# A change to a kernel

A Trainium2 kernel in Tile for eight cores. Each change is traced through the code before it is run; then its result is given, and at the end why.

## The inputs

From the reference program:

~~~python
D_MODEL = 1024
BATCH = 1
SEQ = 1024
DEPTH = 1
D_MIX = D_MODEL
W_A = D_MIX // 2
HA_HEAD_DIM = 128
HA_HEADS = W_A // HA_HEAD_DIM
W_B = D_MIX - W_A
HB_HEAD_DIM = 64
HB_HEADS = W_B // HB_HEAD_DIM
HGRN_CHUNK = 64
DECAY_LORA = max(32, int(round(1.8 * W_B ** 0.5 / 32)) * 32)
AAA_LORA = max(32, int(round(1.8 * W_B ** 0.5 / 32)) * 32)
GATE_LORA = max(32, int(round(0.6 * W_B ** 0.8 / 32)) * 32)
N_HGRN_COLS = 4 * W_A
N_RWKV_COLS = 3 * W_B + DECAY_LORA + AAA_LORA + GATE_LORA
D_IN_PROJ = N_HGRN_COLS + N_RWKV_COLS
D_FF = ((8 * D_MODEL // 3 + 255) // 256) * 256
NORM_EPS = 1e-6
RWKV_GN_EPS = 64e-5
L2_EPS = 1e-12
kernel_name = 'hybrid_hgrn2_rwkv7_macaron'
_first_inputs = setup_float32
~~~

The reference program's inputs, by name, type and shape, before any split over the cores:

~~~text
x: bfloat16 [1, 1024, 1024]
ffn1_norm: bfloat16 [1, 1024]
ffn1_w_gate: bfloat16 [1, 1024, 2816]
ffn1_w_up: bfloat16 [1, 1024, 2816]
ffn1_w_down: bfloat16 [1, 2816, 1024]
mix_norm: bfloat16 [1, 1024]
w_in: bfloat16 [1, 1024, 3744]
hgrn_lb_logits: bfloat16 [2, 512]
hgrn_out_norm: bfloat16 [1, 512]
rwkv_shift_mu: bfloat16 [1, 1696]
rwkv_w0: bfloat16 [1, 512]
rwkv_w2: bfloat16 [1, 32, 512]
rwkv_a0: bfloat16 [1, 512]
rwkv_a2: bfloat16 [1, 32, 512]
rwkv_g2: bfloat16 [1, 96, 512]
rwkv_k_k: bfloat16 [1, 512]
rwkv_k_a: bfloat16 [1, 512]
rwkv_r_k: bfloat16 [1, 8, 64]
rwkv_gn_w: bfloat16 [1, 512]
rwkv_gn_b: bfloat16 [1, 512]
w_out: bfloat16 [1, 1024, 1024]
ffn2_norm: bfloat16 [1, 1024]
ffn2_w_gate: bfloat16 [1, 1024, 2816]
ffn2_w_up: bfloat16 [1, 1024, 2816]
ffn2_w_down: bfloat16 [1, 2816, 1024]
final_norm: bfloat16 [1024]
~~~

## The kernel

This version passes the check below. Parts that the changes do not touch are left out, as marked.

~~~python
from contextlib import ExitStack
import ml_dtypes
import numpy as np
import concourse.bass as bass
import concourse.tile as tile
from concourse import mybir
_N_CORES = 8
C3 = ("core_a", "core_b", "hbm")
BF = mybir.dt.bfloat16
F32 = mybir.dt.float32
AF = mybir.ActivationFunctionType
OP = mybir.AluOpType
G8 = [list(range(8))]
EM05 = 0.6065306597126334
def input_shard_spec() -> dict[str, tuple]:
    return {
        "x": (None, C3, None),
        "ffn1_w_gate": (None, None, C3),
        "ffn1_w_up": (None, None, C3),
        "ffn1_w_down": (None, C3, None),
        "hgrn_lb_logits": (None, ("core_a", "core_b")),
        "rwkv_w0": (None, C3),
        "rwkv_w2": (None, None, C3),
        "rwkv_a0": (None, C3),
        "rwkv_a2": (None, None, C3),
        "rwkv_k_k": (None, C3),
        "rwkv_k_a": (None, C3),
        "rwkv_r_k": (None, C3, None),
        "rwkv_gn_w": (None, C3),
        "rwkv_gn_b": (None, C3),
    }
def _tables():
    i = np.arange(128)
    same = (i[:, None] // 64) == (i[None, :] // 64)
    out = [np.eye(128), np.where(same, 1.0, 0.0)]
    c = np.arange(64)[None, :]
    sl = (i % 64)[:, None]
    for l in range(1, 7):
        b, h = 1 << l, 1 << (l - 1)
        m = (sl // b == c // b) & ((sl // h) % 2 == 0) & ((c // h) % 2 == 1)
        out.append(m.astype(np.float64))
    strict = (c > sl).astype(np.float64)
    incl = (c >= sl).astype(np.float64)
    tail = np.concatenate([strict, incl, strict, incl], axis=1)
    return np.concatenate(out + [tail], axis=1).astype(ml_dtypes.bfloat16)
def kernel(tc: tile.TileContext, ins: dict, outs: list) -> None:
    nc = tc.nc
    V, S, P, T = nc.vector, nc.scalar, nc.gpsimd, nc.tensor
    out = outs[0]
    def bc(ap, axis, n):
        a = ap.unsqueeze(axis)
        sh = list(a.shape)
        sh[axis] = n
        return a.to_broadcast(sh)
    pid_s = nc.sync.partition_id()
    pid_g = nc.gpsimd.partition_id()
    pid_v = nc.vector.partition_id()
    with (
        tc.sbuf_pool(name="W", bufs=1) as W,
        tc.psum_pool(name="PS", bufs=1) as pp,
    ):
        def bank():
            return pp.tile([128, 512], F32, name="b", tag="b", bufs=4)
        def hbank():
            return pp.tile([128, 512], F32, name="h", tag="h", bufs=2)
        def anybank(i):
            return hbank() if i % 3 == 2 else bank()
        tab_np = _tables()
        NT = tab_np.shape[1]
        tab = W.tile([128, NT], BF, name="tab")
        tab_d = nc.inline_tensor(tab_np, name="tabs")
        nc.scalar.dma_start(out=tab[:, 0:128], in_=tab_d[:, 0:128])
        ident = tab[:, 0:128]
        onesbd = tab[:, 128:256]
        mlT = [tab[:, 256 + 64 * k: 320 + 64 * k] for k in range(6)]
        msc = tab[:, 640:896]
        prow = W.tile([12, 128], BF, name="prow")
        nrow = W.tile([28, 128], BF, name="nrow")
        V.memset(prow[:], 0.0)
        w2f = W.tile([128, 128], BF, name="w2f")
        a2f = W.tile([128, 128], BF, name="a2f")
        P.memset(w2f[:], 0.0)
        P.memset(a2f[:], 0.0)
        def nrow_dma(eng, i, nm):
            eng.dma_start(out=nrow[8 * i:min(8 * i + 8, 28), :], in_=ins[nm].rearrange("o (k p) -> (o k) p", p=128))
        nrow_dma(nc.scalar, 0, "ffn1_norm")
        gcol = W.tile([128, 28], F32, name="gcol")
        nh = W.tile([128, 8], F32, name="nh")
        V.memset(nh[:], -0.5)
        x1 = W.tile([128, 1024], F32, name="x1")
        hall = W.tile([128, 8, 1032], BF, name="hall", tag="hall")
        P.memset(hall[:, :, 0:8], 0.0)
        hown = W.tile([128, 8, 136], BF, name="hown")
        wi_q = W.tile([128, 8, 128], BF, name="wi_q", tag="wi_q")
        wi_f = W.tile([128, 8, 128], BF, name="wi_f", tag="wi_f")
        wvi = W.tile([128, 8, 128], BF, name="wvi")
        wvm = W.tile([128, 8, 64], BF, name="wvm")
        muv = W.tile([128, 64], BF, name="muv")
        omv = W.tile([128, 64], F32, name="omv")
        wi_r = W.tile([128, 8, 64], BF, name="wi_r")
        wi_k = W.tile([128, 8, 64], BF, name="wi_k")
        wi_lo = W.tile([128, 8, 64], BF, name="wi_lo")
        wi_gl = W.tile([128, 8, 96], BF, name="wi_gl")
        g2 = W.tile([96, 512], BF, name="g2")
        wg2 = W.tile([128, 8, 2816], BF, name="wg2")
        wu2 = W.tile([128, 3, 2816], BF, name="wu2")
        oall = W.tile([128, 8, 128], BF, name="oall")
        orc = W.tile([128, 8, 128], BF, name="orc")
        ga = W.tile([128, 512], BF, name="ga")
        gb = W.tile([128, 512], BF, name="gb")
        small = W.tile([128, 64], F32, name="small")
        prm = W.tile([128, 24], F32, name="prm")
        rkb = W.tile([128, 1], BF, name="rkb")
        gnw = W.tile([128, 64], BF, name="gnw")
        gnb = W.tile([128, 64], BF, name="gnb")
        def rstd_of(dst, ss, n, scale, eps, scr):
            V.tensor_scalar(out=scr, in0=ss, scalar1=scale, scalar2=eps, op0=OP.mult, op1=OP.add)
            P.tensor_tensor(out=dst, in0=scr, in1=nh[:, 0:n], op=OP.pow)
        epc = W.tile([128, 4], F32, name="epc")
        for i, v in enumerate((1e-6, 64e-5, 1e-30, -0.6931471805599453)):
            V.memset(epc[:, i:i + 1], v)
        EPS = {1e-6: 0, 64e-5: 1}
        def rstd_act(dst, ss, scale, scr, eps=1e-6, after=None):
            with ExitStack() as es:
                if after is not None:
                    es.enter_context(tc.issue_after(after.ins))
                S.activation(out=scr, in_=ss, func=AF.Ln, scale=scale, bias=epc[:, EPS[eps]:EPS[eps] + 1])
                S.activation(out=dst, in_=scr, func=AF.Exp, scale=-0.5)
        wg2r = ins["ffn2_w_gate"].rearrange("o (k p) n -> p (o k) n", p=128)
        wu2r = ins["ffn2_w_up"].rearrange("o (k p) n -> p (o k) n", p=128)
        wd2r = ins["ffn2_w_down"].rearrange("o (k p) n -> p (o k) n", p=128)
        woutr = ins["w_out"].rearrange("o (k p) n -> p (o k) n", p=128)
        def wsl(c0, n, pid=None, step=0):
            a = ins["w_in"].rearrange("o (k p) n -> p (o k) n", p=128)
            if pid is None:
                return a[:, :, c0:c0 + n]
            return a[:, :, bass.ds(c0 + pid * step, n)]
        with tc.sbuf_pool(name="P1", bufs=1) as A:
            wg1 = A.tile([128, 8, 352], BF, name="wg1")
            wu1 = A.tile([128, 8, 352], BF, name="wu1")
            wd1 = A.tile([128, 3, 1024], BF, name="wd1")
            xo = A.tile([128, 1024], BF, name="xo")
            nc.sync.dma_start(out=xo[:], in_=ins["x"][0])
            nc.sync.dma_start(out=wg1[:], in_=ins["ffn1_w_gate"].rearrange("o (k p) n -> p (o k) n", p=128))
            nc.sync.dma_start(out=wu1[:], in_=ins["ffn1_w_up"].rearrange("o (k p) n -> p (o k) n", p=128))
            for i, nm in enumerate(("mix_norm", "ffn2_norm", "hgrn_out_norm")):
                nrow_dma(nc.sync, i + 1, nm)
            wi_ga = A.tile([128, 8, 512], BF, name="wi_ga")
            wdr = ins["ffn1_w_down"]
            def load(dst, src):
                corner = dst[0:1, 0, 0:1] if len(dst.shape) == 3 else dst[0:1, 0:1]
                V.memset(corner, 0.0)
                nc.sync.dma_start(out=dst, in_=src)
            def prefetch(step):
                if step == 0:
                    load(wd1[:, 0:2, :], wdr[0, 0:256, :].rearrange("(k p) n -> p k n", p=128))
                    load(wd1[0:96, 2, :], wdr[0, 256:352, :])
                    load(wi_ga[:], wsl(1536, 512))
                elif step == 1:
                    load(wi_k[:], wsl(2560, 64, pid_s, 64))
                    load(wi_r[:], wsl(2048, 64, pid_s, 64))
                    load(wvi[:, :, 0:64], wsl(3072, 64, pid_s, 64))
                    load(wi_lo[:], wsl(3584, 64))
                    load(wi_f[:], wsl(512, 128, pid_s // 2, 128))
                    load(wi_q[:], wsl(0, 128, pid_s // 2, 128))
                    load(wvi[:, :, 64:128], wsl(1024, 64, pid_s, 64))
                    load(wi_gl[:], wsl(3648, 96))
                    load(g2[:], ins["rwkv_g2"][0])
                elif step < 4:
                    q = step - 2
                    load(wg2[:, 2 * q:2 * q + 2, :], wg2r[:, 2 * q:2 * q + 2, :])
                elif step == 6:
                    for q in (2, 3):
                        load(wg2[:, 2 * q:2 * q + 2, :], wg2r[:, 2 * q:2 * q + 2, :])
                    load(wu2[:, 0:2, :], wu2r[:, 0:2, :])
                    load(wu2[:, 2, :], wu2r[:, 2, :])
            aT = A.tile([128, 3, 1024], BF, name="aT")
            dg = A.tile([128, 128], BF, name="dg")
            def gather(src, gcol0):
                with tc.collective(replica_groups=G8, shared_outs=[hall[:]], sems=2) as cc:
                    for hh in range(2):
                        ps = bank()
                        for k4 in range(4):
                            kd = 4 * hh + k4
                            T.matmul(ps[:, k4 * 128:(k4 + 1) * 128], src[:, kd * 128:(kd + 1) * 128], dg[:], start=True, stop=True)
                        ks = slice(4 * hh, 4 * hh + 4)
                        V.tensor_tensor(out=hown[:, ks, 8:136], in0=ps[:].rearrange("p (k t) -> p k t", k=4), in1=bc(gcol[:, gcol0 + 4 * hh:gcol0 + 4 + 4 * hh], 2, 128), op=OP.mult)
                        inc = cc.remote_dma_broadcast_einops(hall[:, ks, 8:1032], hown[:, ks, 8:136], remote_sem=cc.sems[hh], repeat="R P K F -> S P K (R F)")
                        cc.wait_inc(cc.sems[hh], inc, acquire=[hall[:, ks, :]])
            S.preload_act_table_set("natural_log_exp_and_others")
            jk = A.tile([128, 1024], BF, name="jk", tag="jk", bufs=2)
            S.activation(out=jk[:, 0:512], in_=xo[:, 0:512], func=AF.Square, accum_out=small[:, 0:1])
            V.scalar_tensor_tensor(out=jk[:, 512:1024], in0=xo[:, 512:1024], scalar=1.0, in1=xo[:, 512:1024], op0=OP.mult, op1=OP.mult, accum_out=small[:, 1:2])
            V.tensor_tensor(out=small[:, 2:3], in0=small[:, 0:1], in1=small[:, 1:2], op=OP.add)
            rstd_act(small[:, 4:5], small[:, 2:3], 1.0 / 1024, small[:, 3:4])
            dgi = V.tensor_scalar(out=dg[:], in0=ident, scalar1=small[:, 4:5], scalar2=None, op0=OP.mult)
            ps = bank()
            T.matmul(ps[:, 0:8], nrow[0:8, :], ident[0:8, 0:8], start=True, stop=True)
            with tc.issue_after(dgi.ins):
                V.tensor_copy(gcol[:, 0:8], ps[:, 0:8])
            gather(xo, 0)
            mu = ins["rwkv_shift_mu"]
            pdma = tc.keep_in_program_order(P.dma_start(out=prow[0:3, 0:64], in_=mu[0, 0:1536].rearrange("(c h n) -> c h n", c=3, h=8)[:, bass.ds(pid_g, 1), :].rearrange("c o n -> c (o n)")))
            with tc.issue_after(pdma.ins):
                P.dma_start(out=tab[:, 128:NT], in_=tab_d[:, 128:NT])
                P.dma_start(out=prow[9:11, :], in_=ins["hgrn_lb_logits"][:, :])
                for c, nm in ((3, "rwkv_w0"), (4, "rwkv_a0"), (5, "rwkv_k_k"), (6, "rwkv_k_a")):
# ... lines 208 to 211 left out
                for p in range(2):
                    sl = slice(64 * p, 64 * p + 64)
                    P.dma_start(out=w2f[64 * p:64 * p + 32, sl], in_=ins["rwkv_w2"][0])
                    P.dma_start(out=a2f[64 * p + 32:64 * p + 64, sl], in_=ins["rwkv_a2"][0])
                P.dma_start(out=muv[:], in_=mu[:, bass.ds(pid_g * 64 + 1024, 64)].to_broadcast([128, 64]))
                P.dma_start(out=gnw[:], in_=ins["rwkv_gn_w"][:, :].to_broadcast([128, 64]))
                P.dma_start(out=gnb[:], in_=ins["rwkv_gn_b"][:, :].to_broadcast([128, 64]))
            def gu(ps, w, m, h, kds):
                mm = 128 if m < 2 else 96
                for kd in kds:
                    T.matmul(ps[0:mm, :], w[:, kd, m * 128:m * 128 + mm], hall[:, kd, 8 + h * 512:520 + h * 512], start=(kd == 0), stop=(kd == 7))
            def glu(pg, pu, m, h):
                mm = 128 if m < 2 else 96
                sg = A.tile([128, 512], BF, name="sg", tag="sg", bufs=2)
                si = S.activation(out=sg[0:mm, :], in_=pg[0:mm, :], func=AF.Silu)
                gi = V.tensor_tensor(out=aT[0:mm, m, h * 512:(h + 1) * 512], in0=sg[0:mm, :], in1=pu[0:mm, :], op=OP.mult)
                with tc.issue_after(gi.ins):
                    prefetch(3 * h + m)
# ... lines 230 to 241 left out
            part = A.tile([128, 8, 1024], BF, name="part")
            recv = A.tile([128, 8, 1024], BF, name="recv")
# ... lines 244 to 264 left out
            PIECES = ((0, 512), (512, 256), (768, 256))
            ci = 0
            with tc.collective(replica_groups=G8, shared_outs=[recv[:]], sems=3) as cc:
                for pi, (c0, n) in enumerate(PIECES):
                    per = 512 // n
                    for t2 in range(8 // per):
# ... lines 271 to 280 left out
                        else:
                            V.tensor_copy(dst, src)
                    inc = cc.remote_dma_broadcast_einops(recv[:, :, c0:c0 + n], part[:, :, c0:c0 + n], remote_sem=cc.sems[pi], rearrange="R P S F -> S P R F")
                    cc.wait_inc(cc.sems[pi], inc, acquire=[recv[:, :, c0:c0 + n]])
            x1b = A.tile([128, 1024], BF, name="x1b")
            for pi, (c0, n) in enumerate(PIECES):
                cs = slice(c0, c0 + n)
                ps = bank()
                for r in range(8):
                    T.matmul(ps[:, 0:n], ident, recv[:, r, cs], start=(r == 0), stop=(r == 7))
                V.scalar_tensor_tensor(out=x1[:, cs], in0=ps[:, 0:n], scalar=0.5, in1=xo[:, cs], op0=OP.mult, op1=OP.add)
                jk = A.tile([128, 1024], BF, name="jk", tag="jk", bufs=2)
                S.activation(out=jk[:, 0:n], in_=x1[:, cs], func=AF.Square, accum_out=small[:, 32 + pi:33 + pi])
                V.tensor_copy(x1b[:, cs], x1[:, cs])
            V.tensor_reduce(out=small[:, 36:37], in_=small[:, 32:35], axis=mybir.AxisListType.X, op=OP.add)
            rstd_of(small[:, 38:39], small[:, 36:37], 1, 1.0 / 1024, 1e-6, small[:, 37:38])
            V.tensor_scalar(out=dg[:], in0=ident, scalar1=small[:, 38:39], scalar2=None, op0=OP.mult)
            gather(x1b, 8)
            ps = bank()
            for kd in range(8):
                T.matmul(ps[:], hown[:, kd, 8:136], wi_ga[:, kd, :], start=(kd == 0), stop=(kd == 7))
            tga = A.tile([128, 512], F32, name="tga")
# ... lines 303 to 305 left out
        with tc.sbuf_pool(name="M", bufs=1, reuse_waits="tile") as M:
            etag = {"lox": "e0", "rn": "e0", "lw": "e1", "cP": "e2", "DI": "e2", "eX": "eX2", "oa": "ysb", "osq": "yt"}
            flat = lambda t: t[:].rearrange("p j t -> p (j t)")
            def e32(nm, shape=(8, 64)):
                return M.tile([128] + list(shape), F32, name=nm, tag=etag.get(nm, nm))
            def b1(nm):
                return M.tile([128, 8, 64], BF, name=nm, tag=nm)
            def b2(nm, tag=None, bufs=1):
                return M.tile([128, 8, 128], BF, name=nm, tag=tag or nm, bufs=bufs)
            def behind(*insts):
                st = ExitStack()
                for i in insts:
                    st.enter_context(tc.issue_after(i.ins))
                return st
            def psl(p):
                return slice(64 * p, 64 * p + 64)
            rmask = M.tile([128, 16, 64], BF, name="rmask", tag="rmask")
            P.memset(rmask[:], 1.0)
            P.memset(rmask[:, :, 0:1], 0.0)
            id64 = M.tile([128, 64], F32, name="id64")
            id64b = M.tile([128, 64], BF, name="id64b")
# ... lines 327 to 329 left out
            SC = M.tile([128, 8, 4, 64], BF, name="SC", tag="SC")
            GS = [slice(0, 4), slice(4, 8)]
# ... lines 332 to 365 left out
            def vi_part(ps, g, kds, after, js=range(4)):
                for j4 in js:
                    t0 = 8 + 128 * (4 * g + j4)
                    for kd in kds:
                        with behind(after):
                            T.matmul(ps[:, j4 * 128:(j4 + 1) * 128], hall[:, kd, t0:t0 + 128], wvi[:, kd, :], start=(kd == 0), stop=False, skip_group_check=True)
                            m = T.matmul(ps[:, j4 * 128:j4 * 128 + 64], hall[:, kd, t0 - 1:t0 + 127], wvm[:, kd, :], start=False, stop=(kd == 7), skip_group_check=True)
                return m
            def mix(pss, c, dst):
                om = 15 if c == 8 else 12 + c
                tmp = M.tile([128, 8, 64], F32, name="mixt", tag="mixt", bufs=2)
                for half in range(2):
                    o = pss[half]
                    hs = slice(4 * half, 4 * half + 4)
                    S.activation(out=tmp[:, hs, :], in_=o[:, :, 1:65], func=AF.Copy, scale=prm[:, om:om + 1])
                    V.scalar_tensor_tensor(out=dst[:, hs, :], in0=o[:, :, 0:64], scalar=prm[:, c:c + 1], in1=tmp[:, hs, :], op0=OP.mult, op1=OP.add)
# ... lines 382 to 400 left out
            sq = M.tile([128, 512], BF, name="sq", tag="sq")
# ... lines 402 to 412 left out
            def proj_vi(g, after, ps=None):
                if ps is None:
                    ps = hbank()
                vi_part(ps, g, range(8), after)
                S.copy(vti[:, 4 * g:4 * g + 4, :], ps[:].rearrange("p (j t) -> p j t", j=4))
# ... lines 418 to 433 left out
            AR = M.tile([128, 8, 2, 64], BF, name="AR", tag="AR")
            bh, kh, bp, kp, rk2 = (b1(n) for n in ("bh", "kh", "bp", "kp", "rk2"))
            DI = e32("DI")
# ... lines 437 to 439 left out
            def mmc(stat, mov, js, n=64):
                ps = bank()
                for p in range(2):
                    sl = psl(p)
                    for q, j in enumerate(js):
                        lastmm[0] = T.matmul(ps[sl, q * n:(q + 1) * n], stat(sl, j), mov(sl, j), start=True, stop=True, skip_group_check=True)
                return ps[:, 0:n * len(js)].rearrange("p (j t) -> p j t", t=n)
            GJ = (range(0, 4), range(4, 8))
            J8 = range(8)
            def scores_rb():
                ps = mmc(lambda sl, j: bh[sl, j, :], lambda sl, j: AR[sl, j, 1, :], J8)
                V.tensor_tensor(out=SC[:, :, 1, :], in0=ps, in1=bc(msc4[:, 1], 1, 8), op=OP.mult)
            def scores_k(g):
                ps = mmc(lambda sl, j: kh[sl, j, :], lambda sl, j: AR[sl, j].rearrange("p a t -> p (a t)"), GJ[g], 128)
                V.tensor_tensor(out=SC[:, GS[g], 2:4, :], in0=ps.rearrange("p j (m t) -> p j m t", m=2), in1=bc(msc4[:, 2:4], 1, 4), op=OP.mult)
            def tokmaj(src, dst):
                S.copy(dst, mmc(src, lambda sl, j: id64b[sl, :], J8))
            def sq64(nm, tag=None, bufs=1):
                return M.tile([128, 8, 64], BF, name=nm, tag=tag or nm, bufs=bufs)
# ... lines 459 to 481 left out
            def proj(wt, half):
                ps = hbank()
                for kd in range(8):
                    with behind(ar):
                        T.matmul(ps[:], wt[:, kd, :], hall[:, kd, 8 + 512 * half:8 + 512 * half + 512], start=(kd == 0), stop=(kd == 7))
                return ps[:]
            hg = M.tile([128, 4, 16, 64], F32, name="hg", tag="hg")
            thf, lf, hb, qs = hg[:, 0], hg[:, 1], hg[:, 2], hg[:, 3]
            fl = lambda t: t.rearrange("p n t -> p (n t)")
            HSL = [slice(0, 8), slice(8, 16)]
# ... lines 492 to 495 left out
            RH = M.tile([128, 8, 2, 64], BF, name="RH", tag="kx")
            bpt, kpt = b1("bpt"), b1("kpt")
            cb = M.tile([128, 8], F32, name="cb")
# ... lines 499 to 506 left out
                    anc[l, "V"] = V.tensor_tensor(out=Xp[:, GS[g]], in0=px, in1=bc(id64b[:], 1, 4), op=OP.add)
# ... lines 508 to 526 left out
            for half in range(2):
                ps = proj(wi_q, half)
                tq = M.tile([128, 512], F32, name="tq", tag="mixt", bufs=2)
                with behind(elast):
                    tl = S.activation(out=tq[:], in_=ps, func=AF.Tanh, scale=0.5)
                V.scalar_tensor_tensor(out=fl(qs[:, HSL[half]]), in0=tq[:], scalar=1.0, in1=ps, op0=OP.add, op1=OP.mult)
            P.tensor_copy(hown[:, :, 7:8], hall[:, :, bass.ds(pid_g * 128 + 7, 1)])
            ps = hbank()
            for kd in range(8):
                with behind(ar):
                    T.matmul(ps[0:96, 0:129], wi_gl[:, kd, :], hown[:, kd, 7:136], start=(kd == 0), stop=(kd == 7))
            gl = M.tile([96, 128], F32, name="gl")
            glb = M.tile([96, 128], BF, name="glb")
# ... lines 540 to 559 left out
            UZ = M.tile([128, 8, 2, 64], BF, name="UZ", tag="rx")
# ... lines 561 to 564 left out
            MT, ST = b1("MT"), b1("ST")
            QT = sq64("QT", "asig")
            P.memset(ST[0:64, 0, :], 0.0)
            anc["M", "V"] = V.tensor_tensor(out=MT[:], in0=mmc(lambda sl, j: UZ[sl, j, 1], lambda sl, j: bpt[sl, j], J8), in1=DI[:], op=OP.add)
            pn = pp.tile([128, 2, 512], F32, name="pn", tag="pn", bufs=1)
# ... lines 570 to 594 left out
            with behind(pre2, anc[2, "A"], anc[2, "V"]):
                hex_ = M.tile([128, 3, 16], F32, name="hex")
                qh = M.tile([128, 16, 64], BF, name="qh", tag="qh")
                khh = M.tile([128, 16, 64], BF, name="khh", tag="khh")
                for hs in HSL:
                    S.activation(out=fl(lf[:, hs]), in_=fl(thf[:, hs]), func=AF.Ln, scale=prm[:, 20:21], bias=prm[:, 21:22])
                    S.activation(out=fl(thf[:, hs]), in_=fl(thf[:, hs]), func=AF.Identity, scale=prm[:, 19:20], bias=prm[:, 19:20])
            for h, (va, aa, vb) in enumerate(((anc[2, "V"], anc[4, "A"], anc[5, "V"]), (anc[4, "V"], anc["U", "A"], anc["M", "V"]))):
                hs = HSL[h]
                with behind(va):
                    V.tensor_tensor_scan(out=fl(hb[:, hs]), data0=rmask[:, hs].rearrange("p n t -> p (n t)"), data1=fl(lf[:, hs]), initial=0.0, op0=OP.mult, op1=OP.add)
                    V.tensor_copy(hex_[:, 0, hs], hb[:, hs, 32])
                    P.tensor_tensor(out=hb[:, hs], in0=hb[:, hs], in1=bc(hex_[:, 0, hs], 2, 64), op=OP.subtract)
                    P.tensor_copy(hex_[:, 2, hs], hb[:, hs, 63])
                    P.tensor_tensor(out=hex_[:, 1, hs], in0=hex_[:, 2, hs], in1=hex_[:, 0, hs], op=OP.add)
                with behind(aa, vb):
                    S.activation(out=fl(lf[:, hs]), in_=fl(hb[:, hs]), func=AF.Exp, scale=-1.0)
                    V.tensor_tensor(out=fl(khh[:, hs]), in0=fl(thf[:, hs]), in1=fl(lf[:, hs]), op=OP.mult)
                    S.activation(out=fl(hb[:, hs]), in_=fl(hb[:, hs]), func=AF.Exp)
                    V.scalar_tensor_tensor(out=fl(qh[:, hs]), in0=fl(qs[:, hs]), scalar=0.5, in1=fl(hb[:, hs]), op0=OP.mult, op1=OP.mult)
            with behind(anc["U", "A"]):
                S.activation(out=hex_[:], in_=hex_[:], func=AF.Exp)
            with behind(anc["U", "P"], anc["U", "A"]):
                ktm = b2("ktm")
                for g in range(2):
                    ps = hbank()
                    for j4 in range(4):
                        j = 4 * g + j4
                        T.matmul(ps[:, j4 * 128:(j4 + 1) * 128], khh[:, 2 * j:2 * j + 2, :].rearrange("p n t -> p (n t)"), ident, start=True, stop=True, skip_group_check=True)
                    S.copy(ktm[:, GS[g]], ps[:].rearrange("p (j t) -> p j t", j=4))
                SH = sq64("SH")
                P.memset(SH[:, :, 0:32], 0.0)
                ps = hbank()
                for j in range(8):
                    for p in range(2):
                        n = 2 * j + p
                        for sb in range(2):
                            r0 = 64 * p + 32 * sb
                            T.matmul(ps[r0:r0 + 32, j * 64 + 32 * sb:(j + 1) * 64], khh[:, n, 32 * sb:32 * sb + 32], qh[:, n, 32 * sb:64], start=True, stop=True, skip_group_check=True)
                psv = ps[:].rearrange("p (j t) -> p j t", j=8)
                V.tensor_tensor(out=SH[:, :, 32:64], in0=psv[:, :, 32:64], in1=bc(msc[:, 96:128], 1, 8), op=OP.mult)
                for rs in (slice(0, 32), slice(64, 96)):
                    V.tensor_tensor(out=SH[rs, :, 0:32], in0=psv[rs, :, 0:32], in1=bc(msc[rs, 64:96], 1, 8), op=OP.mult)
            with behind(anc["U", "A"], anc["Q", "V"]):
                us = hg[:, 0].rearrange("p a b -> p (a b)").rearrange("p (v n) -> p v n", n=16)
                dm = hg[:, 1].rearrange("p a b -> p (a b)").rearrange("p (v n) -> p v n", n=16)
                sc_ = hg[:, 3].rearrange("p a b -> p (a b)").rearrange("p (v n) -> p v n", n=16)
                P.tensor_copy(dm, bc(hex_[:, 1, :], 1, 64))
                P.memset(dm[:, :, 0:1], 0.0)
                for p in range(2):
                    sl = psl(p)
                    pu = (hbank, bank)[p]()
                    for j in range(8):
                        T.matmul(pu[:, j * 64:(j + 1) * 64], ktm[sl, j, :], vi[sl, j], start=True, stop=True, skip_group_check=True)
                    V.tensor_tensor(out=us[:, :, p:16:2].rearrange("p v j -> p j v"), in0=pu[:].rearrange("p (j v) -> p j v", j=8), in1=bc(hex_[:, 2, p:16:2], 2, 64), op=OP.mult)
                sp = M.tile([128, 16, 64], BF, name="sp", tag="sp")
                for v in (slice(0, 32), slice(32, 64)):
                    lastscan = V.tensor_tensor_scan(out=fl(sc_[:, v]), data0=fl(dm[:, v]), data1=fl(us[:, v]), initial=0.0, op0=OP.mult, op1=OP.add)
                    anc["S", "V"] = lastscan
                    P.tensor_tensor(out=sp[:, 1:16, v], in0=sc_[:, v, 0:15].rearrange("p v n -> p n v"), in1=bc(hex_[:, 0, 1:16], 2, 32), op=OP.mult)
                P.memset(sp[:, 0, :], 0.0)
            with behind(anc["Y", 1], anc["C", "A"]):
                po = hbank()
                for p in range(2):
                    sl = psl(p)
                    for j in range(8):
                        T.matmul(po[sl, j * 64:(j + 1) * 64], SH[sl, j, :], vi[sl, j], start=(j == 0), stop=False, skip_group_check=True)
                for p in range(2):
                    for j in range(8):
                        T.matmul(po[psl(p), j * 64:(j + 1) * 64], qh[:, 2 * j + p], sp[:, 2 * j + p], start=False, stop=True, skip_group_check=True)
                S.copy(oall[:, :, 0:64], po[:].rearrange("p (j t) -> p j t", j=8))
            ps = hbank()
            with behind(anc["U", "P"], anc["C", "A"]):
                T.matmul(ps[:], glb[:], g2[:], start=True, stop=True)
                S.copy(gb[:], ps[:])
            st = M.tile([128, 6, 8], F32, name="st")
            ysb = e32("ysb")
            ysq = M.tile([128, 2, 4, 64], F32, name="ysq", tag="sq")
            for g in range(2):
                gs = GS[g]
                yv = pys[g][:, 0:256].rearrange("p (j t) -> p j t", j=4)
                S.activation(out=ysq[:, g], in_=yv, func=AF.Square)
                with behind(anc["S", "V"]):
                    V.tensor_reduce(out=st[:, 0, gs], in_=yv, axis=mybir.AxisListType.X, op=OP.add)
                    V.scalar_tensor_tensor(out=st[:, 1, gs], in0=st[:, 0, gs], scalar=-1.0 / 64, in1=st[:, 0, gs], op0=OP.mult, op1=OP.mult)
                    V.tensor_reduce(out=st[:, 2, gs], in_=ysq[:, g], axis=mybir.AxisListType.X, op=OP.add)
                    V.tensor_tensor(out=st[:, 2, gs], in0=st[:, 2, gs], in1=st[:, 1, gs], op=OP.add)
                    rstd_act(st[:, 4, gs], st[:, 2, gs], 1.0 / 64, st[:, 3, gs], eps=64e-5, after=pre2)
                    V.scalar_tensor_tensor(out=ysb[:, gs], in0=bc(st[:, 0, gs], 2, 64), scalar=-1.0 / 64, in1=yv, op0=OP.mult, op1=OP.add)
                    V.tensor_tensor(out=ysb[:, gs], in0=ysb[:, gs], in1=bc(gnw[:], 1, 4), op=OP.mult)
                    V.tensor_tensor(out=ysb[:, gs], in0=ysb[:, gs], in1=bc(st[:, 4, gs], 2, 64), op=OP.mult)
                    anc["O", "V"] = V.tensor_tensor(out=oall[:, gs, 64:128], in0=ysb[:, gs], in1=bon[:, gs], op=OP.add)
            with tc.collective(replica_groups=G8, shared_outs=[orc[:]], sems=2) as cc:
                for a in range(2):
                    cs = slice(64 * a, 64 * a + 64)
                    inc = cc.remote_dma_broadcast_einops(orc[:, :, cs], oall[:, :, cs], remote_sem=cc.sems[a], rearrange="R P S F -> S P R F")
                    cc.wait_inc(cc.sems[a], inc, acquire=[orc[:, :, cs]])
            CH = 1024
            early = [(W, "wi_f", 1), (W, "wi_q", 1), (M, "eN", 1), (M, "k2", 1), (M, "mixt", 2), (M, "mixt", 2), (M, "eX2", 1), (M, "e0", 1), (M, "e1", 1)]
            wu = [[wu2[:, k, q * CH:min((q + 1) * CH, 2816)] for q in range(3)] for k in range(3)]
            hl = W.tile([128, 8256], BF, name="hl", tag="hall")
            for k in range(2):
                nc.sync.dma_start(out=hl[:, 2816 * k:2816 * k + 2816], in_=wu2r[:, 3 + k, :])
                wu.append([hl[:, 2816 * k + q * CH:2816 * k + min((q + 1) * CH, 2816)] for q in range(3)])
            for k in range(5, 8):
                row = []
                for q in range(3):
                    pl, tg, nb = early.pop(0)
                    n = min(CH, 2816 - q * CH)
                    t = pl.tile([128, CH], BF, name=f"wu{k}_{q}", tag=tg, bufs=nb)
                    nc.sync.dma_start(out=t[:, 0:n], in_=wu2r[:, k, q * CH:q * CH + n])
                    row.append(t[:, 0:n])
                wu.append(row)
            wo = []
            for k, (tg, nb) in enumerate([("eP", 1), ("eC", 1), ("kkr", 1), ("bt", 1), ("Xp", 2), ("Xp", 2), ("TT", 2), ("TT", 2)]):
                t = M.tile([128, CH], BF, name=f"wo{k}", tag=tg, bufs=nb)
                nc.sync.dma_start(out=t[:], in_=woutr[:, k, :])
                wo.append(t)
            oT = hl[:, 5632:6656].rearrange("p (k t) -> p k t", k=8)
            x2b = hl[:, 6656:7680]
            wd = []
            with behind(anc["O", "V"]):
                for k, (tg, nb) in enumerate([("RR", 2), ("RR", 2), ("kx", 1), ("rx", 1), ("asig", 1), ("e2", 1), ("AR", 1), ("rmask", 1), ("khh", 1), ("qh", 1), ("ktm", 1), ("SH", 1), ("sp", 1)]):
                    t = M.tile([128, CH], BF, name=f"wd{k}", tag=tg, bufs=nb)
                    load(t[:], wd2r[:, k, :])
                    wd.append(t)
                hgl = M.tile([128, 8192], BF, name="hgl", tag="hg")
                fng, oc = hgl[:, 6144:7168], hgl[:, 7168:8192]
                scl = M.tile([128, 4096], BF, name="scl", tag="SC")
                h3 = scl[:, 3072:4096].rearrange("p (k t) -> p k t", k=8)
                for k in range(13, 22):
                    t = hgl[:, CH * (k - 13):CH * (k - 12)] if k < 19 else scl[:, CH * (k - 19):CH * (k - 18)]
                    load(t, wd2r[:, k, :])
                    wd.append(t)
                load(fng, ins["final_norm"][:].unsqueeze(0).to_broadcast([128, 1024]))
            s2 = M.tile([128, 4, 8], F32, name="s2")
            oa, osq = e32("oa"), e32("osq")
            V.tensor_copy(oa[:], orc[:, :, 0:64])
            S.activation(out=flat(osq), in_=flat(oa), func=AF.Square)
            V.tensor_reduce(out=s2[:, 0, 0:4], in_=osq[:].rearrange("p (h b) v -> p h (b v)", b=2), axis=mybir.AxisListType.X, op=OP.add)
            rstd_act(s2[:, 2, 0:4], s2[:, 0, 0:4], 1.0 / 128, s2[:, 1, 0:4], after=pre2)
            for h in range(4):
                V.scalar_tensor_tensor(out=oc[:, 128 * h:128 * h + 128], in0=oa[:, 2 * h:2 * h + 2, :].rearrange("p b v -> p (b v)"), scalar=s2[:, 2, h:h + 1], in1=ga[:, 128 * h:128 * h + 128], op0=OP.mult, op1=OP.mult)
            V.tensor_tensor(out=oc[:, 512:1024].rearrange("p (r v) -> p r v", r=8), in0=orc[:, :, 64:128], in1=gb[:].rearrange("p (r v) -> p r v", r=8), op=OP.mult)
            for hh in range(2):
                ps = bank()
                for k4 in range(4):
                    kd = 4 * hh + k4
                    T.matmul(ps[:, k4 * 128:(k4 + 1) * 128], oc[:, kd * 128:(kd + 1) * 128], ident, start=True, stop=True)
                if hh == 0:
                    V.tensor_tensor(out=oT[:, 0:4, :], in0=ps[:].rearrange("p (k t) -> p k t", k=4), in1=bc(gcol[:, 24:28], 2, 128), op=OP.mult)
                else:
                    S.copy(oT[:, 4:8, :], ps[:].rearrange("p (k t) -> p k t", k=4))
            pw = [bank(), bank()]
            for kds in (range(4), range(4, 8)):
                for dh in range(2):
                    for kd in kds:
                        T.matmul(pw[dh][:], oT[:, kd, :], wo[kd][:, 512 * dh:512 * dh + 512], start=(kd == 0), stop=(kd == 7))
            for dh in range(2):
                ds = slice(512 * dh, 512 * dh + 512)
                V.tensor_tensor(out=x2b[:, ds], in0=pw[dh][:], in1=x1[:, ds], op=OP.add)
                V.tensor_tensor(out=x1[:, ds], in0=pw[dh][:], in1=x1[:, ds], op=OP.add)
                jb = hbank()
                S.activation(out=jb[:], in_=x1[:, ds], func=AF.Square, accum_out=small[:, 40 + dh:41 + dh])
            V.tensor_tensor(out=small[:, 42:43], in0=small[:, 40:41], in1=small[:, 41:42], op=OP.add)
            rstd_act(small[:, 44:45], small[:, 42:43], 1.0 / 1024, small[:, 43:44], after=pre2)
            rs2 = small[:, 44:45]
            for hh in range(2):
                ps = bank()
                for k4 in range(4):
                    kd = 4 * hh + k4
                    T.matmul(ps[:, k4 * 128:(k4 + 1) * 128], x2b[:, kd * 128:(kd + 1) * 128], ident, start=True, stop=True)
                V.tensor_tensor(out=h3[:, 4 * hh:4 * hh + 4, :], in0=ps[:].rearrange("p (k t) -> p k t", k=4), in1=bc(gcol[:, 16 + 4 * hh:20 + 4 * hh], 2, 128), op=OP.mult)
            K1 = ("lob", "lot", "bh", "kh", "bp", "kp", "rk2", "bpt", "kpt", "vti", "MT", "ST")
            a2T = []
            for c in range(6):
                n = 512 if c < 5 else 256
                pg, pu = bank(), bank()
                c0 = 512 * (c % 2)
                for kd in range(8):
                    T.matmul(pg[:, 0:n], h3[:, kd, :], wg2[:, kd, c * 512:c * 512 + n], start=(kd == 0), stop=(kd == 7))
                for kd in range(8):
                    T.matmul(pu[:, 0:n], h3[:, kd, :], wu[kd][c // 2][:, c0:c0 + n], start=(kd == 0), stop=(kd == 7))
                sg = M.tile([128, 512], F32, name="sg2", tag=("ysb", "yt")[c % 2])
                S.activation(out=sg[:, 0:n], in_=pg[:, 0:n], func=AF.Silu, scale=rs2)
                act = M.tile([128, 512], BF, name="act", tag=K1[2 * c])
                V.scalar_tensor_tensor(out=act[:, 0:n], in0=pu[:, 0:n], scalar=rs2, in1=sg[:, 0:n], op0=OP.mult, op1=OP.mult)
                ps = hbank()
                for q in range(n // 128):
                    T.matmul(ps[:, q * 128:(q + 1) * 128], act[:, q * 128:(q + 1) * 128], ident, start=True, stop=True)
                at = M.tile([128, 4, 128], BF, name="at", tag=K1[2 * c + 1])
                S.copy(at[:, 0:n // 128, :].rearrange("p k t -> p (k t)"), ps[:, 0:n])
                a2T += [at[:, q, :] for q in range(n // 128)]
            for dh in range(2):
                ds = slice(512 * dh, 512 * dh + 512)
                ps = bank()
                for k in range(22):
                    T.matmul(ps[:], a2T[k], wd[k][:, ds], start=(k == 0), stop=(k == 21))
                V.scalar_tensor_tensor(out=x1[:, ds], in0=ps[:], scalar=0.5, in1=x1[:, ds], op0=OP.mult, op1=OP.add)
                jb = hbank()
                S.activation(out=jb[:], in_=x1[:, ds], func=AF.Square, accum_out=small[:, 48 + dh:49 + dh])
            V.tensor_tensor(out=small[:, 50:51], in0=small[:, 48:49], in1=small[:, 49:50], op=OP.add)
            rstd_of(small[:, 52:53], small[:, 50:51], 1, 1.0 / 1024, 1e-6, small[:, 51:52])
            og = W.tile([128, 8, 1024], BF, name="og", tag="hall")
            outr = out.rearrange("b (r p) n -> p (b r) n", p=128)
            with tc.collective(replica_groups=G8, shared_outs=[og[:]], sems=2) as cc:
                for dh in range(2):
                    ds = slice(512 * dh, 512 * dh + 512)
                    V.scalar_tensor_tensor(out=oc[:, ds], in0=x1[:, ds], scalar=small[:, 52:53], in1=fng[:, ds], op0=OP.mult, op1=OP.mult)
                    inc = cc.remote_dma_broadcast_einops(og[:, :, ds], oc[:, ds], remote_sem=cc.sems[dh], repeat="R P F -> S P R F")
                    cc.wait_inc(cc.sems[dh], inc, acquire=[og[:, :, ds]])
            for dh in range(2):
                ds = slice(512 * dh, 512 * dh + 512)
                nc.sync.dma_start(out=outr[:, :, ds], in_=og[:, :, ds])
~~~

## The check

Each version is built for the chip and then run in the instruction-level simulator with its race detector on. The run must end, and the outputs must be finite and agree with the reference within bounds. A version can fail by a data race, a semaphore race, a deadlock, NaN or inf, wrong values, a read of memory that it has not written, or a refusal by the build. The simulator fills memory that was never written with NaN and refuses most reads of bytes that still belong to an earlier tile. Tile gives a tile its slot at its first write; tiles of one tag take their slots in the order in which the code first writes them, while other ready work may be reordered; a deadlock over slots is found when the kernel is built. The race detector takes semaphore waits and drains, with what follows from them, as order. Queue order serves between TensorE's matmuls and transposes, except in the row-tile case below; on another engine it does not order a compute instruction's write after an earlier compute instruction's read, whatever the distance. It also counts as data races, when nothing orders them, two engines on one PSUM bank and 32-partition quadrant, reads included; two matmuls from different row tiles of one tiling mode into one bank and quadrant; and two Pool instructions in which different Q7 cores both read or both write the same 16 partitions, the cores being counted from each operand's start partition. A wait on an engine's compute instruction covers its earlier compute instructions. Most reads of SBUF or PSUM bytes last written under another tensor's name are refused, padding included.

## Change 1, to the kernel above

~~~diff
--- before.py
+++ after.py
@@ -4,6 +4,7 @@
 import concourse.bass as bass
 import concourse.tile as tile
 from concourse import mybir
+from concourse.replica_groups import PhysicalAddress, get_dma_mask_from_physical, logical_to_physical_core_id
 _N_CORES = 8
 C3 = ("core_a", "core_b", "hbm")
 BF = mybir.dt.bfloat16
@@ -797,12 +798,22 @@
             rstd_of(small[:, 52:53], small[:, 50:51], 1, 1.0 / 1024, 1e-6, small[:, 51:52])
             og = W.tile([128, 8, 1024], BF, name="og", tag="hall")
             outr = out.rearrange("b (r p) n -> p (b r) n", p=128)
+            for dh in range(2):
+                ds = slice(512 * dh, 512 * dh + 512)
+                V.scalar_tensor_tensor(out=oc[:, ds], in0=x1[:, ds], scalar=small[:, 52:53], in1=fng[:, ds], op0=OP.mult, op1=OP.mult)
             with tc.collective(replica_groups=G8, shared_outs=[og[:]], sems=2) as cc:
-                for dh in range(2):
-                    ds = slice(512 * dh, 512 * dh + 512)
-                    V.scalar_tensor_tensor(out=oc[:, ds], in0=x1[:, ds], scalar=small[:, 52:53], in1=fng[:, ds], op0=OP.mult, op1=OP.mult)
-                    inc = cc.remote_dma_broadcast_einops(og[:, :, ds], oc[:, ds], remote_sem=cc.sems[dh], repeat="R P F -> S P R F")
-                    cc.wait_inc(cc.sems[dh], inc, acquire=[og[:, :, ds]])
+                for arm in tc.SwitchCoreId([mybir.EngineType.Pool], n=512):
+                    rank = arm.logical % 8
+                    base = arm.logical - rank
+                    phys = [logical_to_physical_core_id(base + q, arm.node_id_4) for q in range(8)]
+                    masks = [get_dma_mask_from_physical(p, phys[0]) for p in phys]
+                    root = PhysicalAddress.from_phys(phys[0], node_id=arm.node_id_4)
+                    for dh in range(2):
+                        ds = slice(512 * dh, 512 * dh + 512)
+                        cc.remote_dma(og[:, rank, ds], oc[:, ds], remote_sem=cc.sems[dh], pid=root.pnc, routing_id=root.rid, dma_engine_mask=masks[rank])
+                    if rank == 0:
+                        for dh in range(2):
+                            cc.wait_inc(cc.sems[dh], sum(m.bit_count() for m in masks), acquire=[og[:, :, 512 * dh:512 * dh + 512]])
             for dh in range(2):
                 ds = slice(512 * dh, 512 * dh + 512)
                 nc.sync.dma_start(out=outr[:, :, ds], in_=og[:, :, ds])
~~~

### Trace

1. Hunks, without judgement.
 - Import hunk: adds `PhysicalAddress`, `get_dma_mask_from_physical` and `logical_to_physical_core_id`. They are used at build time only.
 - Final block, first part: the two `V.scalar_tensor_tensor` writes of `oc[:, ds]` move out of the collective and in front of it. Operands are unchanged: `x1`, `small[:, 52:53]`, `fng`.
 - Final block, second part: two `remote_dma_broadcast_einops` with their two `wait_inc` become a per-core switch on Pool. It has `cc.remote_dma(og[:, rank, ds], oc[:, ds], ...)` twice per arm, and a `wait_inc` only under `if rank == 0`.
 - Unchanged after it: two `nc.sync.dma_start(out=outr[:, :, ds], in_=og[:, :, ds])`.
 - Touched: `og` (tag "hall", `[128, 8, 1024]` BF, 16384 bytes per partition), `oc` (in `hgl`), `cc.sems[0]` and `cc.sems[1]`. No PSUM bank and no new tile.

2. The moved Vector writes. `oc` is `hgl[:, 7168:8192]` and `fng` is `hgl[:, 6144:7168]`; they are disjoint.
 For dh=0 the write covers hgl columns 7168 to 7679, for dh=1 columns 7680 to 8191.
 The earlier readers of `oc` are the transposing matmuls `T.matmul(ps[...], oc[:, kd * 128:(kd + 1) * 128], ident, ...)`. Their result goes through `oT`, `pw`, `x1`, the squares and `small[:, 52:53]`, which is the scalar operand here. So the new write follows those reads through data.
 `fng` is loaded by `load(fng, ins["final_norm"]...)`, in the same tile and under the same name. All operands are SBUF, with one fp32 `[128, 1]` scalar, which VectorE takes. Nothing arises here; both halves are merely written before the first send.

3. Shapes of the send. `og[:, rank, ds]` is 128 × 512 and `oc[:, ds]` is 128 × 512, both BF. That is 1024 bytes per partition, with the partition in dim 0.
 - Rank 0, dh=0: columns 0 to 511 of row 0 of `og`.
 - Rank 3, dh=1: columns 512 to 1023 of row 3.
 - Rank 7, dh=1: columns 512 to 1023 of row 7.
 The sixteen regions are disjoint and together cover 8 × 1024 columns. Two senders therefore do not collide in one byte.

4. Where do the sends land? The arm computes `rank = arm.logical % 8`, `base = arm.logical - rank`, then `phys` for base to base+7, and `root = PhysicalAddress.from_phys(phys[0], ...)`.
 Every arm passes `pid=root.pnc, routing_id=root.rid`. For logical 0, 3 and 7, base is 0 and the destination is core 0 in all three.
 The removed call was `remote_dma_broadcast_einops(og[:, :, ds], oc[:, ds], ..., repeat="R P F -> S P R F")`, where S runs over all destinations. Before, each core received eight rows. Now core 0 receives eight rows and cores 1 to 7 receive none.

5. Semaphore count on the root. Core 0 waits for `sum(m.bit_count() for m in masks)` on `cc.sems[dh]`.
 Sender q uses `masks[rank]` with rank = q, so the sum takes each sender's mask once, if each engine in a mask posts one increment.
 The Trainium skill's page on DMA says that each participating engine's last descriptor makes a strongly ordered +1 write after that engine's data. A wait for the full total then means that all data landed.
 The two halves use two different semaphores, so the dh=1 sends cannot fill dh=0's count. The skill does not say how a remote send with an explicit mask counts, but the sum agrees with that model. No shortfall can be derived.

6. The waits removed. Before, every core executed `cc.wait_inc(cc.sems[0], ...)` and `cc.wait_inc(cc.sems[1], ...)`, each with an `acquire` of the half of `og`. Now ranks 1 to 7 execute neither.
 Would a core hang? Nobody increments `cc.sems` on cores 1 to 7, and nobody there waits on them, so no wait is left unsatisfied. On core 0 the eight senders supply both counts.
 Does the source stay valid? Nothing writes `oc` after the send, so there is no later overwrite to race with it.

7. Who reads `og` after that? The two output DMAs stand outside `for arm in tc.SwitchCoreId(...)` and outside any `rank == 0` test, so all eight cores issue them.
 Trip dh=0 reads `og[:, 0:8, 0:512]`; trip dh=1 reads `og[:, 0:8, 512:1024]`.
 - On core 0 all eight rows have arrived, and the acquire covers both halves.
 - On core 1, candidate writers of `og` are a local instruction or a remote send aimed at core 1. The arms contain only `cc.remote_dma` to the root, and core 1's own row 1 also goes to the root. No memset, copy or load writes `og` anywhere else. The writer set is empty on cores 1 to 7.

8. What do those bytes hold on core 1? `og` takes tag "hall" in `W`, which has `bufs=1`, and follows `hl` and `hall` in the same slot.
 `hl` was written in columns 0 to 5631 by the `wu2r` loads, 5632 to 6655 as `oT` and 6656 to 7679 as `x2b`. Columns 7680 to 8191 were never written under `hl` and keep `hall`'s data.
 `og` spans flat columns 0 to 8191. The first output DMA's first row, columns 0 to 511, thus meets bytes last written under the name `hl`.
 Such a read is refused whether or not that core's `out` would be compared.

9. Could a race come first on the same DMA? On cores 1 to 7 no remote write reaches `og`, so no write stands beside the read. On core 0 the acquire orders the read after both semaphores. The last readers of the slot on core 0 are matmuls that feed `oc` through data. The other cores' sends need core 0's readiness; the collective with `shared_outs=[og[:]]` is still there to carry that. No race is derivable.

10. Build side. The switch names Pool only, and the sends and waits are Pool's to issue. `oc` and `og` are both SBUF. Space does not change. No printed line gives the builder a reason to refuse an arm without a wait, though that stays the less visible part.

11. Weighing. The certain fault is on cores 1 to 7: `in_=og[:, :, ds]` reads a tile that nothing on those cores ever writes, in a slot still holding `hl` and `hall` data. It occurs on every schedule. Were the refusal absent, those cores would output stale bytes, which would be wrong values; the refused read comes earlier. The forecast is a read of another tile's data.

Verdict before the run: it reads memory that it has not written, or goes out of bounds (chance of passing: 7 in 100).

### Result

The version read memory that it had not written, or went out of bounds.

~~~text
concourse.bass_interp.WorkerFailure: Worker process crashed during simulation: 2 (exit code 1), 3 (exit code 1), 5 (exit code 1), 6 (exit code 1), 7 (exit code 1)
Worker 2 raised RuntimeError: Attempt to read data for sbuf tensor og_2293 (id: 190) accessed memory that's potentially conflicting with
- hl_1902 (line 696, id: 136)
(The other workers' errors are in this exception's `raised`, and on stderr.)
~~~

## Trying a fix

Steps 7 and 8 found this fault: workers 2, 3, 5, 6 and 7 crashed, and worker 2's output read of `og_2293` met bytes of `hl_1902`. Only the root receives rows, so the repair confines both output DMAs to rank 0.

~~~diff
--- before.py
+++ after.py
@@ -815,5 +815,7 @@
                         for dh in range(2):
                             cc.wait_inc(cc.sems[dh], sum(m.bit_count() for m in masks), acquire=[og[:, :, 512 * dh:512 * dh + 512]])
-            for dh in range(2):
-                ds = slice(512 * dh, 512 * dh + 512)
-                nc.sync.dma_start(out=outr[:, :, ds], in_=og[:, :, ds])
+            for arm in tc.SwitchCoreId([mybir.EngineType.SP], n=512):
+                if arm.logical % 8 == 0:
+                    for dh in range(2):
+                        ds = slice(512 * dh, 512 * dh + 512)
+                        nc.sync.dma_start(out=outr[:, :, ds], in_=og[:, :, ds])
~~~

Ranks 1 to 7 then issue no read of `og`, while rank 0 still waits for both announced totals before its two reads. The new risks are an SP switch with arms that hold no instruction, and a check that may compare `out` on every core, where seven would be unwritten. The second risk weighs more, since the earlier crash hid it. Chance of passing: 62 in 100.

The patched version passed the check.

The pass confirms that with both output DMAs confined to rank 0 no core reads an unwritten `og`, and that the check accepts a version in which cores 1 to 7 store nothing to `out`; the patched version was not run on a chip. The patch cures the fault and adds no order. It gives up seven cores' copies of `out`, which the root-only sends could not fill. No other printed line reads `og`.

## Why change 1 failed

The rule, from the check's text, is that most reads of SBUF or PSUM bytes last written under another tensor's name are refused. Before the change, `repeat="R P F -> S P R F"` pushed all rows to every core. The join's padded count releases a later reader without data.

On a chip (not run) cores 1 to 7 of the failing version would store stale bytes into `out`; whether those copies are used is not printed.

The trace in hindsight. Step 7 decided it ("The writer set is empty on cores 1 to 7"), and step 8 named the tile that the message reports.

Step 6 is false three times. "every core executed `cc.wait_inc`": the call executes nothing by default, it declares a count for the later users of the buffers in `acquire`. "nobody there waits on them": a reader after the join waits for the largest count over the arms, and the join pads the others. "Nobody increments `cc.sems` on cores 1 to 7" falls with it, since the padding raises the count there. The absence of a hang holds for that reason.

Step 10's "the sends and waits are Pool's to issue" is false likewise for the waits: without `block_collective=True` these `wait_inc` calls make no Pool wait of their own.

Step 9's remark on core 0's readiness is a guess. The result settles the doubt about refusal by the build: the version built and ran. The pass of the patched version bears out that the unguarded output reads were the fault.

To carry over. When a broadcast becomes a gather to one root, list for each core who still writes the receive buffer, and check that every reader after the switch runs only on cores where something writes what it reads, here the root; a padded count at the join releases any other reader without data.
